# A change to a kernel

A Trainium2 kernel in raw Bass. Each change is traced through the code before it is run; then its result is given, and at the end why.

## The inputs

From the reference program:

~~~python
D_MODEL = 1024
BATCH = 1
SEQ = 1024
DEPTH = 1
HEAD_DIM = 64
NSA_HEADS = 4
NSA_KV_HEADS = 1
NSA_GROUP = NSA_HEADS // NSA_KV_HEADS
CMP_BLOCK = 32
CMP_STRIDE = 16
SEL_BLOCK = 32
SEL_TOPK = 4
WINDOW = 512
FORCE_SCORE = 1.0e4
S5_WIDTH = 256
S5_GROUP = 16
S5_GROUPS = S5_WIDTH // S5_GROUP
S5_STATE = 64
SB_HEADS = 4
D_FF = 2048
CONV_WIDTH = 3
Q_BLOCK = 128
NORM_EPS = 1e-6
NEG_INF = -1e30
N_BRANCHES = 3
NSA_Q = NSA_HEADS * HEAD_DIM
NSA_KV = NSA_KV_HEADS * HEAD_DIM
SB_WIDTH = SB_HEADS * HEAD_DIM
OFF_NSA_Q = 0
OFF_CMP = OFF_NSA_Q + NSA_Q
OFF_SEL = OFF_CMP + 2 * NSA_KV
OFF_WIN = OFF_SEL + 2 * NSA_KV
OFF_NSA_G = OFF_WIN + 2 * NSA_KV
OFF_S5 = OFF_NSA_G + NSA_HEADS * 3
OFF_SB = OFF_S5 + S5_WIDTH
OFF_MG = OFF_SB + 3 * SB_WIDTH
IN_COLS = OFF_MG + N_BRANCHES * D_MODEL
kernel_name = 'hybrid_nsa_s5_stickbreak_convffn'
~~~

The reference program's inputs, by name, type and shape:

~~~text
x: float32 [1, 1024, 1024]
norm_mix: float32 [1, 1024]
w_in: float32 [1, 1024, 4748]
nsa_q_gain: float32 [1, 64]
nsa_k_gain: float32 [1, 3, 64]
cmp_pe: float32 [1, 32, 64]
cmp_wk: float32 [1, 1, 32, 64, 64]
cmp_wv: float32 [1, 1, 32, 64, 64]
s5_a_re: float32 [1, 16, 64]
s5_a_im: float32 [1, 16, 64]
s5_log_dt: float32 [1, 16]
s5_b_re: float32 [1, 16, 64, 16]
s5_b_im: float32 [1, 16, 64, 16]
s5_c_re: float32 [1, 16, 16, 64]
s5_c_im: float32 [1, 16, 16, 64]
s5_d: float32 [1, 16, 16]
s5_w_glu: float32 [1, 256, 256]
w_br_nsa: float32 [1, 256, 1024]
w_br_s5: float32 [1, 256, 1024]
w_br_sb: float32 [1, 256, 1024]
w_out: float32 [1, 1024, 1024]
norm_ffn: float32 [1, 1024]
w_up: float32 [1, 1024, 4096]
conv_w: float32 [1, 3, 4096]
conv_b: float32 [1, 4096]
w_down: float32 [1, 2048, 1024]
~~~

## The kernel

This version passes the check below. Parts that the changes do not touch are left out, as marked.

~~~python
from contextlib import ExitStack
import concourse.bass as bass
from concourse import mybir
F32 = mybir.dt.float32
F32R = mybir.dt.float32r
BF16 = mybir.dt.bfloat16
I32 = mybir.dt.int32
ALU = mybir.AluOpType
ACT = mybir.ActivationFunctionType
AX = mybir.AxisListType
P = 128
D = 1024
L = 1024
KC = D // P
TB = L // P
HALF = 512
# ... lines 17 to 21 left out
FF = 2048
# ... lines 23 to 36 left out
PANELS = [("col", OFF_S5), ("col", OFF_S5 + P)]
# ... lines 38 to 47 left out
P_NSAMERGE = len(PANELS)
# ... lines 49 to 61 left out
def program(nc, x, norm_mix, w_in, nsa_q_gain, nsa_k_gain, cmp_pe, cmp_wk, cmp_wv,
# ... lines 63 to 65 left out
    with ctx:
        def sb(name, shape, dt=F32, at=ctx):
            return at.enter_context(nc.sbuf_tensor(name, shape, dt))
        def sem(name):
            return ctx.enter_context(nc.semaphore(name))
        ps = ctx.enter_context(nc.psum_tensor("ps", [P, 8, HALF], F32))
        hTh = sb("hTh", [P, KC, L], F32R)
        plain = ExitStack()
        low32 = sb("low32", [P, KC, L], at=plain)
        plain.close()
        hTl = sb("hTl", [P, KC, L], F32R)
# ... lines 77 to 90 left out
        gain2 = sb("gain2", [P, KC])
        minus_gain2 = sb("minus_gain2", [P, KC])
# ... lines 93 to 95 left out
        convw = sb("convw", [P, 3, 32])
# ... lines 97 to 108 left out
        arena2 = sb("arena2", [P, 2048], at=mix)
        arena3 = sb("arena3", [P, 4112], at=mix)
        branch = ExitStack()
        br_h = sb("br_h", [P, 2, L], F32R, at=branch)
        br_l = sb("br_l", [P, 2, L], F32R, at=branch)
        branch.close()
        work0 = sb("work0", [P, 4096], at=mix)
        mix.close()
# ... lines 117 to 122 stand in the diff
        plain.close()
        hxl = sb("hxl", [P, 12, HALF], F32R, at=ffn)
        ffn.close()
        down = ExitStack()
        sb("act_again", [P, 10, L], at=down)
        sb("conv_again", [P, 2, 2, L], at=down)
        act_back = sb("act_back", [P, 6, L], at=down)
# ... lines 130 to 136 stand in the diff
        uT = arena2[:, :].rearrange("p (a n) -> p a n", a=2)
# ... lines 138 to 244 left out
        def S(name):
            if name not in sems:
                sems[name] = sem(name)
            return sems[name]
# ... lines 249 to 266 left out
        landed, per_slot = [], [0, 0]
# ... lines 268 to 270 left out
        v_dram = nc.dram_tensor("v_down", (4, FF // 2, HALF), F32, kind="Internal").ap()
        act_dram = nc.dram_tensor("act_spill", (6, P, L), F32, kind="Internal").ap()
# ... lines 273 to 276 left out
        ROWS, PIECES = [], []
# ... lines 278 to 287 left out
        PV_OPS = [i for i, (row, *rest) in enumerate(PIECES) if ROWS[row][2] % 2]
        PV_EVEN = {i: PARTNER[ROWS[PIECES[i][0]][:2] + (ROWS[PIECES[i][0]][2] - 1,), PIECES[i][1]] for i in PV_OPS}
        PV_COUNT = {}
        for count, i in enumerate(PV_OPS):
# ... lines 292 to 314 left out
        for i in range(NPC + LAG_OUT + 1):
# ... lines 316 to 323 left out
            if i - LAG_PV in PV_EVEN:
                PLAN.append(("pv", i - LAG_PV))
            if i - LAG_OUT in N_END:
                PLAN.append(("o", N_END[i - LAG_OUT]))
# ... lines 328 to 336 stand in the diff
        DN_RIGHT = [("w", 1, 0), ("w", 0, 0), ("v", 0), ("v", 1), ("w", 1, 1), ("v", 2), ("v", 3)]
        DN_OUT = [(0, 0), (0, 0), (1, 1), (1, 0), (1, 0), (1, 1), (0, 1)]
        DN_GROUP = [0, 1, 0, 1, 0, 1, 1]
# ... lines 340 to 346 stand in the diff
        AT = {piece: n for n, piece in enumerate(STREAM)}
        whf, wlf, rawf = [x[:, :, :].rearrange("p a n -> p (a n)") for x in (wh, wl, raw)]
        def w_slot(n):
            s = (n + 2) % 5
            return slice(s * HALF, (s + 1) * HALF)
        def used(eng, n):
            j, i = STREAM[n]
            if j == "dn" and i % 8 == 7:
                eng.wait_ge(S("y_ready"), 4 * (i // 8 + 1))
            else:
                eng.wait_ge(S("fw_used"), len([1 for a, b in STREAM[:n + 1] if a != "dn" or b % 8 != 7]))
        def dn_consumed(eng, c):
# ... lines 359 to 377 stand in the diff
        RAW_SLOT = dict(zip(LOADS[:5], (2, 3, 4, 0, 1)))
        RAW_AFTER, RAW_COUNT, per = {}, {}, [16] * 5
        for n, piece in enumerate(LOADS):
            if n >= 5:
                step, old = FREED[n - 5]
# ... lines 383 to 403 stand in the diff
                k = 4 * ("n2", "s1", "s4").index(name) + kc
                return hxh[:, k, :], hxl[:, k, :]
            t = T0 if name in ("a11", "a12") else T1
            k = kc + 4 * (name in ("a12", "a22"))
# ... lines 408 to 425 left out
        def _(eng):
            def load_x(tiles):
                for t in tiles:
                    eng.dma_start(merged[:, t, :], x[0, t * P:(t + 1) * P, :]).then_inc(S(f"landed{t}"), 16)
# ... lines 430 to 433 left out
            def load(dst, src, name="const_in"):
                eng.dma_start(dst, src, allow_slow_non_contiguous=True).then_inc(S(name), 16)
# ... lines 436 to 445 left out
            def load_s5():
# ... lines 447 to 454 left out
                for ri, b in enumerate((s5_b_re, s5_b_im)):
                    load(braw[ri].rearrange("p (i c) -> p i c", c=16), b[0].rearrange("(i g) p c -> (g p) i c", g=2), "s5_in")
# ... lines 457 to 471 stand in the diff
                dst = raw[:, p % 2, :]
                landing = S(f"w_in{p % 2}")
                if kind == "col":
                    eng.dma_start(dst[:, 0:1024].rearrange("p (k n) -> p k n", k=KC),
# ... lines 476 to 521 left out
                if p == P_NSAPROJ + 2:
                    eng.wait_ge(S("pv_done"), NJ)
                    eng.dma_start(cmp_w[0:HD], cmp_wk[0, 0].rearrange("l d e -> d l e")).then_inc(S("cmpw_in"), 16)
# ... lines 525 to 534 stand in the diff
                        eng.dma_start(merged[:, 4 * hf:4 * hf + 4, :],
                                      x[0, hf * HALF:(hf + 1) * HALF, :].rearrange("(t p) d -> p t d", p=P)
                                      ).then_inc(S("x_again"), 16)
            def load_block(piece):
                j, name = piece
                if piece in RAW_AFTER:
                    eng.wait_ge(S("fw_split"), RAW_AFTER[piece])
                if j == "dn":
# ... lines 543 to 548 left out
                    dst = raw_block(piece)
                else:
# ... lines 551 to 553 left out
                    dst = raw_block(piece).rearrange("p (k n) -> p k n", k=4)
                eng.dma_start(dst, src).then_inc(S(f"landed{RAW_SLOT[piece]}"), 16)
            def load_res(i):
                g, hf = i // 2, i % 2
                eng.dma_start(res[g][:, 4 * hf:4 * hf + 4, :],
                              x2_dram[hf * HALF:(hf + 1) * HALF, g * HALF:(g + 1) * HALF]
                              .rearrange("(t p) d -> p t d", p=P)).then_inc(S("res_in" if i else "res_in0"), 16)
# ... lines 561 to 570 left out
            for piece in LOADS[5:]:
                load_block(piece)
                j, name = piece
                if name == "w11" and 3 <= j < 9:
                    eng.wait_ge(S("act_done"), j - 2)
                    eng.dma_start(act_dram[j - 3], act_slot(j - 3)).then_inc(S("act_out"), 16)
                if piece == ("dn", 0):
                    eng.wait_ge(S("v_saved"), 512)
                if piece == ("dn", 8):
                    used(eng, AT[15, 4])
                    eng.wait_ge(S("act_out"), 96)
                if j == "dn" and 8 <= name < 14:
                    eng.dma_start(act_back[:, name - 8, :], act_dram[name - 8]).then_inc(S(f"landed{5 + (name - 8) // 2}"), 16)
                if piece == ("dn", 15):
                    eng.wait_ge(S("act_done"), 16)
                    eng.wait_ge(S("x2_saved"), 32)
                if j == "dn" and name in (15, 19, 23, 27):
                    load_res({15: 0, 19: 3, 23: 2, 27: 1}[name])
            for m, g, hf in ((1, 0, 0), (4, 1, 0), (5, 1, 1)):
                eng.wait_ge(S("y_added"), 4 * (m + 1))
                eng.dma_start(out[0, hf * HALF:(hf + 1) * HALF, g * HALF:(g + 1) * HALF]
                              .rearrange("(t p) d -> p t d", p=P), res[g][:, 4 * hf:4 * hf + 4, :]
# ... lines 593 to 599 left out
        def _(eng):
            seq = [0]
            def then(ins):
                seq[0] += 1
                ins.then_inc(S("pool_seq"), 1)
                eng.wait_ge(S("pool_seq"), seq[0])
# ... lines 606 to 676 left out
                then(eng.memset(qT[64:65, :, h, :], SLOPES[h]))
# ... lines 678 to 693 stand in the diff
                    landed_block(eng, (j, "w12"))
                elif v == 2:
                    landed_block(eng, (j, "w22"))
                    eng.wait_ge(S("fw_split"), W_COUNT["low", AT[j, 2]])
                elif v == 4:
                    eng.wait_ge(S("fw_split"), W_COUNT["sum", j, 2])
                to, a, b = {1: (w11, w11, w12), 2: (w11, w11, w22), 3: (w12, w12, w22), 4: (w21, w11, w21)}[v]
                eng.tensor_tensor(to, a, b, ALU.add).then_inc(S("fw_split"), 1)
            def weight_low(n):
                eng.wait_ge(S("fw_hi"), n + 1)
                eng.tensor_tensor(wlf[:, w_slot(n)], raw_piece(n), whf[:, w_slot(n)].bitcast(F32), ALU.subtract
# ... lines 705 to 738 stand in the diff
            mm = eng.matmul
            def mm3(out_, ah, al, bh, bl, first, last):
                mm(out_, ah, bh, start=first, stop=False, skip_group_check=True)
                mm(out_, ah, bl, start=False, stop=False, skip_group_check=True)
                return mm(out_, al, bh, start=False, stop=last, skip_group_check=True)
            def norm_transposes(tag, hf, groups=range(KC)):
                eng.wait_ge(S("ident_ready"), 1)
# ... lines 746 to 752 stand in the diff
                        eng.wait_ge(S("x2_part"), TB + g + 1)
# ... lines 754 to 760 stand in the diff
                eng.wait_ge(S("w_split"), p + 1)
            def col_half(p, hf, bank, part=None, low=None):
                s = p % 2
                for kc in range(KC) if part is None else (2 * part, 2 * part + 1):
                    w = slice(kc * P, (kc + 1) * P)
                    t = slice(hf * HALF, (hf + 1) * HALF)
                    if low is not None:
                        eng.wait_ge(S("n1lo"), low + kc + 1)
# ... lines 769 to 772 left out
            def row_panels(p, bank_free):
                for i in range(2):
                    panel_ready(p + i)
                    s = (p + i) % 2
                    for b in range(4):
                        if i == 0:
                            bank_free(b)
                        for r in range(2):
                            tb = 2 * b + r
                            for k in range(4):
                                kc = 4 * i + k
# ... lines 784 to 1220 left out
            for g in range(2):
                for i in range(4):
# ... lines 1223 to 1225 left out
                    for tb in (4, 5, 6, 7, 0, 1, 2, 3) if g == 0 and i == 0 else range(TB):
# ... lines 1227 to 1236 left out
                        for k in range(2):
                            kc = 2 * i + k
                            eng.wait_ge(S("mT_lo"), kc + 1)
# ... lines 1240 to 1247 left out
            def up_product(j, i):
                n = AT[j, i]
                eng.wait_ge(S("fw_split"), W_COUNT["low", n])
# ... lines 1251 to 1272 stand in the diff
                eng.wait_ge(S("fw_split"), W_COUNT["low", n])
                if c % 2 == 0:
                    eng.wait_ge(S("dn_x"), f + 1)
                for tb in range(4):
# ... lines 1277 to 1282 left out
                    ins = mm3(ps[:, 4 * DN_GROUP[m] + tb, :], ah[:, c % 2, t], al[:, c % 2, t],
                              whf[:, w_slot(n)], wlf[:, w_slot(n)], m < 3 and kc == 0, kc == 7)
                    if kc == 7:
                        ins.then_inc(S("y_ready"), 1)
# ... lines 1287 to 1297 stand in the diff
                    up_product(j, i)
        @block.scalar
        def _(eng):
            seq = [0]
            def then(ins):
                seq[0] += 1
                ins.then_inc(S("act_seq"), 1)
                eng.wait_ge(S("act_seq"), seq[0])
# ... lines 1306 to 1317 left out
            def norm_high(tag, gain, hf):
                for g in range(hf * KC, hf * KC + KC):
                    c = g % KC
                    eng.wait_ge(S(tag + "ps"), g + 1)
                    eng.activation(hTh[:, c, hf * HALF:(hf + 1) * HALF], ps[:, n_bank(g), :], ACT.Copy,
                                   scale=gain[:, c:c + 1]).then_inc(S(tag + "hi"), 1)
            x_ready = lambda tb: eng.wait_ge(S(f"landed{tb}"), 16)
            norm_tiles("n1", x_ready, 0, 4)
            eng.wait_ge(S("gain_in"), 16)
            norm_high("n1", gain1, 0)
            norm_tiles("n1", x_ready, 4, TB)
            norm_high("n1", gain1, 1)
            def evac(m):
                t = slice(m % 2 * HALF, (m % 2 + 1) * HALF)
                if m < 4:
                    dst = uT[:, m // 2, t]
                elif m < 12:
                    dst = (qS if m < 8 else kS)[:, m // 2 % 2, t]
                else:
                    dst = vS[:, 2 * (m - 12):2 * (m - 12) + 2, :].rearrange("p a b -> p (a b)")
# ... lines 1338 to 1441 left out
            for op in PLAN:
# ... lines 1443 to 1483 left out
                elif kind == "tp":
                    eng.wait_ge(S("pT_ps"), n + 1)
                    if n >= 4:
                        eng.wait_ge(S("pv_nsa"), PV_COUNT[n - 4])
# ... lines 1488 to 1491 left out
                    eng.activation(pT_slot(n % 4, nb), src, ACT.Copy).then_inc(S("pT_read"), 1)
            def mixed_high(j):
                eng.wait_ge(S("merge_done"), 16 + 2 * j + 2)
                dst = first_h[:, j, :] if j < 3 else hTh[:, j, :]
                eng.activation(dst, merged[:, j, :], ACT.Copy, scale=0.5).then_inc(S("mT_hi"), 1)
# ... lines 1497 to 1504 left out
            def weight_high(n):
                j, i = STREAM[n]
                if n < 5:
                    eng.wait_ge(S("prod"), prod_after[NP - 2 + (n > 2)])
                else:
# ... lines 1510 to 1524 stand in the diff
                               ACT.Identity, bias=convb[:, j + 16 * k:j + 16 * k + 1],
                               scale=convw[:, 2, j + 16 * k:j + 16 * k + 1]).then_inc(S("tap2"), 1)
            def gelu(j):
                eng.wait_ge(S("up_read"), 2 * j + 1)
                eng.activation(conv[:, j % 2, 0, :], conv[:, j % 2, 0, :], GELU).then_inc(S("gelu_done"), 1)
            def copy_x(j, i):
                used(eng, AT[j, i])
                before = ADD_COUNT[j, 4 if i == 3 else i] - 1
                if before:
                    eng.wait_ge(S("up_add"), before)
# ... lines 1535 to 1542 stand in the diff
                m, u = f // 4, f % 4
                high = dn_split(f)[0]
                if m == 0:
                    used(eng, AT[15, u // 2])
                    eng.wait_ge(S("act_done"), 10 + 2 * u)
# ... lines 1548 to 1554 stand in the diff
                    eng.wait_ge(S("dn_sum"), DN_SUM[m] + u + 1)
                elif m == 5:
# ... lines 1557 to 1562 stand in the diff
            norm_tiles("n2", x2_ready, 0, 4)
# ... lines 1564 to 1608 stand in the diff
            tt, ts, stt = eng.tensor_tensor, eng.tensor_scalar, eng.scalar_tensor_tensor
            def then(ins):
                seq[0] += 1
                ins.then_inc(S("dve_seq"), 1)
                eng.wait_ge(S("dve_seq"), seq[0])
# ... lines 1614 to 1628 left out
            def norm_low(tag, gain, hf):
                for g in range(hf * KC, hf * KC + KC):
# ... lines 1631 to 1633 left out
                    stt(hTl[:, c, t], ps[:, n_bank(g), :], gain[:, c:c + 1], hTh[:, c, t].bitcast(F32),
                        ALU.mult, ALU.subtract).then_inc(S(tag + "lo"), 1)
# ... lines 1636 to 1640 left out
            norm_tiles("n1", 0, 4)
            norm_low("n1", gain1, 0)
            norm_tiles("n1", 4, TB)
# ... lines 1644 to 1869 left out
            def sb_o(g):
                h2, q = UNITS[g]
                dst = qS if g < 1 else mixT
                eng.tensor_copy(dst[:, h2 // 2, q * HALF:(q + 1) * HALF], ps[:, OUT_BANK[g], :]).then_inc(S("o_read"), 1)
# ... lines 1874 to 1894 left out
            for m in range(16, 22):
                p = P_NSAPROJ
                evac(m, prod_before(p) + m - 15 if m < 18 else prod_before(p + 2) + m - 17)
# ... lines 1898 to 1904 stand in the diff
# ... lines 1905 to 1923 left out
            ts(small[:, 0:48], small[:, 0:48], 1.0 / HD, EPS, ALU.mult, ALU.add).then_inc(S("qk_ms"), 1)
# ... lines 1925 to 1934 left out
            for b in range(4):
                eng.wait_ge(S("kT_ps"), b + 1)
                dst = kselT if b < 2 else kwinT
# ... lines 1938 to 2065 left out
            for k in range(2):
                then(eng.tensor_copy(br_h[:, k, :], mixT[:, k, :]))
                tt(br_l[:, k, :], mixT[:, k, :], br_h[:, k, :].bitcast(F32), ALU.subtract).then_inc(S("br_ready"), 1)
            def mixed_low(j):
                eng.wait_ge(S("mT_hi"), j + 1)
                high, low = (first_h[:, j, :], first_l[:, j, :]) if j < 3 else (hTh[:, j, :], hTl[:, j, :])
                stt(low, merged[:, j, :], 0.5, high.bitcast(F32), ALU.mult, ALU.subtract).then_inc(S("mT_lo"), 1)
# ... lines 2073 to 2087 left out
            norm_tiles("n2", 0, 4, lambda tb: x2_part(1, tb + 2))
            x2_part(1, 6)
# ... lines 2090 to 2118 stand in the diff
                eng.wait_ge(S("up_copied"), COPY_COUNT[j, {1: 1, 4: 3, 5: 5}[i]])
                to = ps[:, up_bank(j, {1: "c11", 4: "c12", 5: "c22"}[i]), :]
                tt(to, to, x_copy[:, :], ALU.add).then_inc(S("up_add"), 1)
            def taps(j, k):
# ... lines 2123 to 2127 left out
                stt(buf[:, 1:L], src[:, 0:L - 1], w(1), buf[:, 1:L], ALU.mult, ALU.add).then_inc(S("tap1"), 1)
                eng.wait_ge(S("tap1"), 2 * j + k + 1)
                stt(buf[:, 2:L], src[:, 0:L - 2], w(0), buf[:, 2:L], ALU.mult, ALU.add).then_inc(S("up_read"), 1)
            def ffn_pair(j):
                for k in range(2):
                    taps(j, k)
                eng.wait_ge(S("up_read"), 2 * j + 2)
                eng.wait_ge(S("gelu_done"), j + 1)
                if 2 <= j < 8:
                    eng.wait_ge(S("act_out"), 16 * (j - 1))
                tt(act_slot(j), conv[:, j % 2, 0, :], conv[:, j % 2, 1, :], ALU.mult).then_inc(S("act_done"), 1)
            eng.wait_ge(S("x2_saved"), 32)
            def dn_sum(f):
# ... lines 2141 to 2144 left out
                whole = dn_plain(f)
# ... lines 2146 to 2152 stand in the diff
                    ins = stt(whole, a11, -1.0, a22, ALU.mult, ALU.subtract)
# ... lines 2154 to 2157 left out
            def dn_low(f):
                high, low = dn_split(f)
                eng.wait_ge(S("dn_hi_x"), f + 1)
                src = dn_plain(f) if f // 4 in DN_SUM else dn_direct(f)
                tt(low, src, high.bitcast(F32), ALU.subtract).then_inc(S("dn_x"), 1)
            def dn_s3(u):
                a11, a12, a21, a22 = [act_part(k, hf, u) for hf in range(2) for k in range(2)]
                tt(a11, a11, a21, ALU.subtract).then_inc(S("dn_in_place"), 1)
            def dn_d(u):
                a11, a12, a21, a22 = [act_part(k, hf, u) for hf in range(2) for k in range(2)]
                tt(a12, a22, a12, ALU.subtract).then_inc(S("dn_in_place"), 1)
            def y_out(m):
                g, hf = DN_OUT[m]
                if m == 0:
                    eng.wait_ge(S("res_in0"), 16)
                elif m == 2:
                    eng.wait_ge(S("res_in"), 48)
                for tb in range(4):
                    eng.wait_ge(S("y_ready"), 4 * m + tb + 1)
                    eng.wait_ge(S("y_added"), 4 * m)
                    a = res[g][:, 4 * hf + tb, :]
                    tt(a, a, ps[:, 4 * DN_GROUP[m] + tb, :], ALU.subtract if g else ALU.add).then_inc(S("y_added"), 1)
# ... lines 2180 to 2193 stand in the diff
                if 8 <= f < 12:
# ... lines 2195 to 2202 left out
def kernel(**inputs):
# ... lines 2204 to 2209 left out
    for name in _INS:
        a = _np.ascontiguousarray(inputs[name])
        arrays[f"in_{name}"] = a
        args.append(nc.dram_tensor(f"in_{name}", a.shape, _mybir.dt.from_np(a.dtype), kind="ExternalInput").ap())
# ... lines 2214 to 2218 left out
~~~

## The check

Each version is built for the chip and then run in the instruction-level simulator with its race detector on. The run must end, and the outputs must be finite and agree with the reference within bounds. A version can fail by a data race, a semaphore race, a deadlock, NaN or inf, wrong values, a read of memory that it has not written, or a refusal by the build. The simulator fills memory that was never written with NaN and refuses most reads of bytes that still belong to an earlier tile.

## Change 1, to the kernel above

~~~diff
--- before.py
+++ after.py
@@ -117,6 +117,9 @@
         ffn = ExitStack()
         act = sb("act", [P, 10, L], at=ffn)
         conv = sb("conv", [P, 2, 2, L], at=ffn)
+        plain = ExitStack()
+        hxh32 = sb("hxh32", [P, 12, HALF], at=plain)
+        plain.close()
         hxh = sb("hxh", [P, 12, HALF], F32R, at=ffn)
         plain = ExitStack()
         hx32 = sb("hx32", [P, 12, HALF], at=plain)
@@ -130,7 +133,7 @@
         res1 = sb("res1", [P, TB, HALF], at=down)
         down.close()
         x_copy = small
-        vsum = [arena2[:, HALF * i:HALF * (i + 1)] for i in range(4)]
+        vsum = [[t[:, HALF * i:HALF * (i + 1)] for i in range(4)] for t in (arena2, arena3)]
         res = [conv[:, :, :, :].rearrange("p a b (c n) -> p (a b c) n", n=HALF), res1[:, :, :]]
         xn = [arena1[:, 1024 * i:1024 * (i + 1)] for i in range(6)]
         w_mix = {0: w_br_nsa, 1: w_br_s5, 2: w_br_sb}
@@ -328,9 +331,7 @@
             take = round(len(rest) / (NPC - i)) if i < NPC else 0
             PLAN += rest[:take]
             rest = rest[take:]
-        def n_bank(g, tag="n1"):
-            if tag == "n2" and g >= 8:
-                return (4, 6, 7, 3)[g % 4]
+        def n_bank(g):
             return g if g < 8 else 4 + g % 4
         UP_LEFT = ["a11", "a12", "s1", "n2", "s4", "s3", "a22"]
         DN_LEFT = ["a12", "a11", "s1", "n2", "s4", "s3", "a22"]
@@ -340,7 +341,7 @@
         DN_AFTER = {2: 0, 3: 1, 4: 2, 5: 3, 6: 5}
         DN_SUM = {2: 0, 3: 4, 4: 8}
         NPAIR, NPIECE = 28, 56
-        STREAM = [(0, 0), (0, 1), (1, 0), (0, 2), (0, 3), (0, 4), (1, 1), (0, 5), (1, 2), (0, 6), (1, 3), (1, 4)]
+        STREAM = [(0, i) for i in range(4)] + [(1, i) for i in range(5)]
         for j in range(2, 16):
             STREAM += [(j, 0), (j - 1, 5), (j, 1), (j - 1, 6), (j, 2), (j, 3), (j, 4)]
         STREAM += [("dn", 0), (15, 5), ("dn", 1), (15, 6)] + [("dn", c) for c in range(2, NPIECE)]
@@ -359,19 +360,23 @@
             used(eng, AT["dn", c])
         W_STEPS = []
         for n, (j, i) in enumerate(STREAM):
-            W_STEPS += [("sum", j, 2)] if i == 3 and j != "dn" else []
+            W_STEPS += [("sum", j, 2)] if i == 3 and j not in (0, "dn") else []
             W_STEPS += [("low", n)]
-            if j != "dn":
+            if j not in (0, "dn"):
                 W_STEPS += [("sum", j, 1)] if i == 1 else [("sum", j, 3), ("sum", j, 4)] if i == 4 else []
         W_COUNT = {step: k + 1 for k, step in enumerate(W_STEPS)}
-        LOADS = [(0, "w11"), (0, "w21"), (1, "w11"), (0, "w12"), (0, "w22")]
+        LOADS = [(0, "w11"), (0, "w21"), (0, "w12"), (0, "w22"), (1, "w11")]
         for j in range(1, 16):
             LOADS += [(j, "w21"), (j, "w12"), (j, "w22")] + ([(j + 1, "w11")] if j < 15 else [])
         LOADS += [("dn", c) for c in range(NPIECE)]
         FREED = []
+        UP_RAW = [["w11", "w21", "w12", "w22"]] + 15 * [["w11", "w21", "w11", "w11", "w22", "w12", "w21"]]
         for step in W_STEPS:
             if step[0] == "low":
                 j, i = STREAM[step[1]]
+                if j == 0:
+                    FREED.append((step, (0, UP_RAW[0][i])))
+                    continue
                 FREED += [(step, (j, i))] if j == "dn" else [(step, (j, {5: "w12", 6: "w21"}[i]))] if i in (5, 6) else []
             elif step[2] in (3, 4):
                 FREED.append((step, (step[1], {3: "w22", 4: "w11"}[step[2]])))
@@ -383,21 +388,21 @@
                 RAW_SLOT[piece], RAW_AFTER[piece] = RAW_SLOT[old], W_COUNT[step]
             per[RAW_SLOT[piece]] += 16
             RAW_COUNT[piece] = per[RAW_SLOT[piece]]
-        UP_RAW = ["w11", "w21", "w11", "w11", "w22", "w12", "w21"]
         def raw_block(piece):
             s = RAW_SLOT[piece]
             return rawf[:, s * HALF:(s + 1) * HALF]
         def raw_piece(n):
             j, i = STREAM[n]
-            return raw_block((j, i) if j == "dn" else (j, UP_RAW[i]))
+            return raw_block((j, i) if j == "dn" else (j, UP_RAW[j][i]))
         def landed_block(eng, piece):
             eng.wait_ge(S(f"landed{RAW_SLOT[piece]}"), RAW_COUNT[piece])
-        UP_ADDS = [(j, i) for j, i in STREAM if j != "dn" and i in (1, 4, 5)]
+        UP_ADDS = [(j, i) for j, i in STREAM if j not in (0, "dn") and i in (1, 4, 5)]
         ADD_COUNT = {piece: k + 1 for k, piece in enumerate(UP_ADDS)}
-        UP_COPIES = [(j, i) for j, i in STREAM if j != "dn" and i in (1, 2, 3, 5)]
+        UP_COPIES = [(j, i) for j, i in STREAM if j not in (0, "dn") and i in (1, 2, 3, 5)]
         COPY_COUNT = {piece: k + 1 for k, piece in enumerate(UP_COPIES)}
         def up_bank(j, name):
             return 4 * (j % 2) + {"c11": 0, "c21": 1, "c12": 2, "c22": 3}[name]
+        V_AFTER = {P_NSAMERGE + k: e for e, k in enumerate((1, 2, 3, 4, 5, 6, 10, 11))}
         T0, T1 = slice(0, HALF), slice(HALF, L)
         def h_block(name, kc):
             if name in ("n2", "s1", "s4"):
@@ -457,15 +462,17 @@
                 for ri, c in enumerate((s5_c_re, s5_c_im)):
                     load(craw[ri].rearrange("p (m s) -> p m s", m=2), c[0].rearrange("(m a) c s -> (a c) m s", m=2), "s5_in")
             def load_v(e):
-                if e:
-                    eng.wait_ge(S("v_saved"), 64 * e)
+                if e >= 8:
+                    return
+                if e >= 2:
+                    eng.wait_ge(S("v_saved"), 64 * (e - 1))
                 for i, (k, g) in enumerate(((0, 0), (0, 1), (1, 1), (1, 0))):
-                    eng.dma_start(vsum[i], w_down[0, k * D + e * P:k * D + (e + 1) * P, g * HALF:(g + 1) * HALF]
-                                  ).then_inc(S("v_in"), 16)
+                    eng.dma_start(vsum[e % 2][i], w_down[0, k * D + e * P:k * D + (e + 1) * P, g * HALF:(g + 1) * HALF]
+                                  ).then_inc(S(f"landed{5 + e % 2}"), 16)
             def save_v(e):
                 eng.wait_ge(S("v_sum"), 4 * (e + 1))
                 for i, v in enumerate((0, 2, 1, 3)):
-                    eng.dma_start(v_dram[v, e * P:(e + 1) * P, :], vsum[i]).then_inc(S("v_saved"), 16)
+                    eng.dma_start(v_dram[v, e * P:(e + 1) * P, :], vsum[e % 2][i]).then_inc(S("v_saved"), 16)
             for p, (kind, arg) in enumerate(PANELS):
                 if p >= 2:
                     eng.wait_ge(S("w_split"), p - 1)
@@ -525,10 +532,12 @@
                     eng.dma_start(cmp_w[HD:P], cmp_wv[0, 0].rearrange("l d e -> d l e")).then_inc(S("cmpw_in"), 16)
                 if p == P_NSAMERGE + 2:
                     eng.wait_ge(S("pT_ps"), NPC)
-                if P_NSAMERGE + 3 <= p < P_NSAMERGE + 11:
-                    save_v(p - P_NSAMERGE - 3)
-                if P_NSAMERGE + 2 <= p < P_NSAMERGE + 10:
-                    load_v(p - P_NSAMERGE - 2)
+                    eng.wait_ge(S("pv_nsa"), len(PV_OPS))
+                    load_v(0)
+                    load_v(1)
+                if p - 2 in V_AFTER:
+                    save_v(V_AFTER[p - 2])
+                    load_v(V_AFTER[p - 2] + 2)
                 if p == P_OUT + 3:
                     eng.wait_ge(S("mT_lo"), KC)
                     for hf in range(2):
@@ -678,16 +687,16 @@
             eng.memset(zero1[:, :], 0.0).then_inc(S("nsa_consts"), 1)
             eng.wait_ge(S("nsa_consts"), 1)
             def sum_v(e):
-                w11, w12, w22, w21 = vsum
-                eng.wait_ge(S("v_in"), 64 * (e + 1))
+                w11, w12, w22, w21 = vsum[e % 2]
+                eng.wait_ge(S(f"landed{5 + e % 2}"), 16 + 64 * (e // 2 + 1))
                 for i, (to, a, b) in enumerate(((w11, w11, w12), (w12, w12, w22), (w22, w11, w22), (w21, w22, w21))):
                     if i:
                         eng.wait_ge(S("v_sum"), 4 * e + i)
                     eng.tensor_tensor(to, a, b, ALU.add).then_inc(S("v_sum"), 1)
             for p in range(P_NSAPROJ + 9, NP):
                 split_panel(p)
-                if P_NSAMERGE + 1 <= p < P_NSAMERGE + 9:
-                    sum_v(p - P_NSAMERGE - 1)
+                if p in V_AFTER:
+                    sum_v(V_AFTER[p])
             def weight_sum(j, v):
                 w11, w12, w21, w22 = [raw_block((j, name)) for name in ("w11", "w12", "w21", "w22")]
                 if v == 1:
@@ -705,34 +714,30 @@
                                   ).then_inc(S("fw_split"), 1)
             def weight_piece(n):
                 j, i = STREAM[n]
-                if j != "dn" and i == 3:
+                if j not in (0, "dn") and i == 3:
                     weight_sum(j, 2)
                 weight_low(n)
-                if j != "dn" and i == 1:
+                if j not in (0, "dn") and i == 1:
                     weight_sum(j, 1)
-                if j != "dn" and i == 4:
+                if j not in (0, "dn") and i == 4:
                     weight_sum(j, 3)
                     weight_sum(j, 4)
             for n in range(3):
                 weight_piece(n)
-            eng.wait_ge(S("v_saved"), 512)
             for c in range(KC):
                 eng.wait_ge(S("n2lo"), c + 1)
                 eng.tensor_tensor(hx32[:, c if c < 4 else c + 4, :], hTh[:, c, T0].bitcast(F32),
                                   hTl[:, c, T0].bitcast(F32), ALU.add).then_inc(S("h_pool"), 1)
-            for n in (3, 4):
+                if c == 3:
+                    weight_piece(3)
+            for n in range(4, AT[1, 4]):
                 weight_piece(n)
             for c in range(4):
-                eng.wait_ge(S("n2hi"), 22 + 2 * c)
-                for k in (c, 8 + c):
-                    eng.tensor_tensor(hxl[:, k, :], hx32[:, k, :], hxh[:, k, :].bitcast(F32), ALU.subtract
-                                      ).then_inc(S("h_pool"), 1)
-            weight_piece(5)
-            for c in range(4):
-                eng.wait_ge(S("n2hi"), 29 + c)
-                eng.tensor_tensor(hTl[:, c, T1], low32[:, c, T1], hTh[:, c, T1].bitcast(F32), ALU.subtract
+                eng.wait_ge(S("n2hi"), 25 + c)
+                eng.wait_ge(S("n2lo"), 33 + c)
+                eng.tensor_tensor(hxl[:, c, :], hx32[:, c, :], hxh[:, c, :].bitcast(F32), ALU.subtract
                                   ).then_inc(S("h_pool"), 1)
-            for n in range(6, len(STREAM)):
+            for n in range(AT[1, 4], len(STREAM)):
                 weight_piece(n)
         @block.tensor
         def _(eng):
@@ -746,7 +751,7 @@
                 for c in groups:
                     g = hf * KC + c
                     if tag == "n2" and g >= 8:
-                        eng.wait_ge(S("n2lo"), (5, 7, 8, 8, 9, 10, 11, 12)[g - 8])
+                        eng.wait_ge(S("n2lo"), (5, 6, 7, 8, 10, 12, 15, 16)[g - 8])
                     elif g >= 8:
                         eng.wait_ge(S(tag + "lo"), g - 3)
                     elif tag == "n2":
@@ -754,7 +759,7 @@
                     for k in range(4):
                         t = 4 * hf + k
                         eng.wait_ge(S(tag + "xn"), t + 1)
-                        ins = eng.transpose(ps[:, n_bank(g, tag), k * P:(k + 1) * P],
+                        ins = eng.transpose(ps[:, n_bank(g), k * P:(k + 1) * P],
                                             xn[t % 6][:, c * P:(c + 1) * P], ident[:, :])
                     ins.then_inc(S(tag + "ps"), 1)
             def panel_ready(p):
@@ -1251,22 +1256,32 @@
                 bank = up_bank(j, ("c21", "c11", "c12", "c21", "c12", "c21", "c21")[i])
                 if j >= 2 and i < 3:
                     eng.wait_ge(S("up_read"), 2 * (j - 2) + 1 + (i == 2))
-                if j == 1 and i in (1, 2):
-                    eng.wait_ge(S("n2lo"), 28 + i)
+                if j == 1 and i < 3:
+                    eng.wait_ge(S("n2lo"), (26, 25, 27)[i])
                 if i >= 3:
                     eng.wait_ge(S("up_copied"), COPY_COUNT[j, {3: 1, 4: 2, 5: 3, 6: 5}[i]])
                 for kc in range(4):
-                    if j == 0:
-                        if i < 2:
-                            eng.wait_ge(S("n2lo"), max(2, 4 * i + kc + 1))
-                        elif i in (2, 6):
-                            eng.wait_ge(S("n2lo"), 19 + 3 * kc if i == 2 else 29 + kc)
-                        else:
-                            eng.wait_ge(S("h_pool"), {3: 9 + 2 * kc, 4: 10 + 2 * kc, 5: 17 + kc}[i])
+                    if j == 1 and i in (2, 4, 5):
+                        eng.wait_ge(S("n2lo"), {2: 29, 4: 41, 5: 37}[i] + kc)
+                    elif j == 1 and i == 3:
+                        eng.wait_ge(S("h_pool"), 9 + kc)
                     ah, al = h_block(UP_LEFT[i], kc)
                     w = slice(w_slot(n).start + kc * P, w_slot(n).start + (kc + 1) * P)
                     ins = mm3(ps[:, bank, :], whf[:, w], wlf[:, w], ah, al, kc == 0 and i < 3, kc == 3)
                 ins.then_inc(S("fw_used"), 1)
+            def plain_half(k, hf):
+                for kc in range(KC):
+                    n = AT[0, 2 * k + kc // 4]
+                    if hf == 0 and kc % 4 == 0:
+                        eng.wait_ge(S("fw_split"), W_COUNT["low", n])
+                    if k == 0:
+                        eng.wait_ge(S("n2lo"), (9, 11, 13, 14, 17, 18, 19, 20)[kc] if hf else kc + 1)
+                    t = T1 if hf else T0
+                    w = slice(w_slot(n).start + kc % 4 * P, w_slot(n).start + (kc % 4 + 1) * P)
+                    ins = mm3(ps[:, 2 * k + hf, :], whf[:, w], wlf[:, w], hTh[:, kc, t], hTl[:, kc, t],
+                              kc == 0, kc == KC - 1)
+                    if hf and kc % 4 == 3:
+                        ins.then_inc(S("fw_used"), 1)
             def dn_piece(c):
                 n, m, kc, f = AT["dn", c], c // 8, c % 8, c // 2
                 ah, al = dn_split(f)
@@ -1287,11 +1302,13 @@
                 if kc < 7:
                     ins.then_inc(S("fw_used"), 1)
             norm_transposes("n2", 0)
-            up_product(0, 0)
+            plain_half(0, 0)
             norm_transposes("n2", 1, range(4))
-            up_product(0, 1)
+            plain_half(1, 0)
             norm_transposes("n2", 1, range(4, KC))
-            for j, i in STREAM[2:]:
+            plain_half(0, 1)
+            plain_half(1, 1)
+            for j, i in STREAM[4:]:
                 if j == "dn":
                     dn_piece(i)
                 else:
@@ -1510,15 +1527,18 @@
                     used(eng, n - 5)
                 if j == "dn":
                     landed_block(eng, (j, i))
-                elif i in (0, 1, 4):
-                    landed_block(eng, (j, UP_RAW[i]))
+                elif j == 0 or i in (0, 1, 4):
+                    landed_block(eng, (j, UP_RAW[j][i]))
                 else:
                     eng.wait_ge(S("fw_split"), W_COUNT["sum", j, {2: 1, 3: 2, 5: 3, 6: 4}[i]])
                 eng.activation(whf[:, w_slot(n)], raw_piece(n), ACT.Copy).then_inc(S("fw_hi"), 1)
             def conv_first(j, k):
                 u = j % 2
-                used(eng, AT[j, 6])
-                eng.wait_ge(S("up_add"), ADD_COUNT[j, 5 if k else 1])
+                if j:
+                    used(eng, AT[j, 6])
+                    eng.wait_ge(S("up_add"), ADD_COUNT[j, 5 if k else 1])
+                else:
+                    used(eng, AT[0, 1 + 2 * k])
                 if j >= 2:
                     eng.wait_ge(S("act_done"), j - 1)
                 eng.activation(conv[:, u, k, :], ps[:, 4 * u + 2 * k:4 * u + 2 * k + 2, :].rearrange("p a b -> p (a b)"),
@@ -1535,8 +1555,8 @@
                 eng.activation(x_copy[:, :], ps[:, up_bank(j, "c21"), :], ACT.Copy).then_inc(S("up_copied"), 1)
             def copy_z(j):
                 used(eng, AT[j, 2])
-                if j < 2:
-                    eng.wait_ge(S("n2lo"), 32 - j)
+                if j == 1:
+                    eng.wait_ge(S("n2lo"), 28)
                 eng.activation(ps[:, up_bank(j, "c22"), :], ps[:, up_bank(j, "c12"), :], ACT.Copy
                                ).then_inc(S("up_copied"), 1)
             def dn_high(f):
@@ -1548,7 +1568,7 @@
                 elif m == 1:
                     used(eng, AT[15, 5 + u // 2])
                     if u < 3:
-                        eng.wait_ge(S(f"landed{5 + u}"), 48)
+                        eng.wait_ge(S(f"landed{5 + u}"), 304 if u < 2 else 48)
                 else:
                     dn_consumed(eng, 2 * (f - 8) + 1)
                 if m in DN_SUM:
@@ -1557,6 +1577,13 @@
                     eng.wait_ge(S("dn_in_place"), u + 1)
                 src = dn_plain(f) if m in DN_SUM else dn_direct(f)
                 eng.activation(high, src, ACT.Copy).then_inc(S("dn_hi_x"), 1)
+            def h_high(g):
+                eng.wait_ge(S("n2ps"), g + 1)
+                eng.activation(hTh[:, g % KC, T1], ps[:, n_bank(g), :], ACT.Copy, scale=gain2[:, g % KC:g % KC + 1]
+                               ).then_inc(S("n2hi"), 1)
+            def h_plain(g):
+                eng.activation(hx32[:, g - 4, :], ps[:, n_bank(g), :], ACT.Copy, scale=gain2[:, g - KC:g - KC + 1]
+                               ).then_inc(S("n2hi"), 1)
             x2_ready = lambda tb: eng.wait_ge(S("x2_part"), TB + tb + 1)
             for n in range(3):
                 weight_high(n)
@@ -1564,45 +1591,56 @@
             norm_high("n2", gain2, 0)
             weight_high(3)
             norm_tiles("n2", x2_ready, 4, TB)
+            for g, plain_too in ((8, True), (9, True), (10, False), (11, False)):
+                h_high(g)
+                if plain_too:
+                    h_plain(g)
+            h_plain(10)
+            h_plain(11)
+            for g in range(12, 16):
+                h_high(g)
+            weight_high(4)
+            weight_high(5)
             eng.wait_ge(S("v_saved"), 512)
-            for c in range(KC):
-                eng.wait_ge(S("n2ps"), KC + c + 1)
-                dst = hx32[:, 4 + c, :] if c < 4 else hTh[:, c, T1]
-                eng.activation(dst, ps[:, n_bank(KC + c, "n2"), :], ACT.Copy, scale=gain2[:, c:c + 1]
-                               ).then_inc(S("n2hi"), 1)
             for c in range(4):
-                eng.wait_ge(S("n2lo"), 13 + c)
+                eng.wait_ge(S("n2lo"), 21 + c)
                 eng.activation(hxh[:, 4 + c, :], hx32[:, 4 + c, :], ACT.Copy).then_inc(S("n2hi"), 1)
-            weight_high(4)
+            weight_high(6)
             for c in range(4):
-                for k, count in ((c, 17 + 3 * c), (8 + c, 18 + 3 * c)):
-                    eng.wait_ge(S("n2lo"), count)
-                    eng.activation(hxh[:, k, :], hx32[:, k, :], ACT.Copy).then_inc(S("n2hi"), 1)
-            weight_high(5)
+                eng.wait_ge(S("n2lo"), 25 + c)
+                eng.activation(hxh[:, c, :], hx32[:, c, :], ACT.Copy).then_inc(S("n2hi"), 1)
+            weight_high(7)
+            used(eng, AT[0, 2])
             for c in range(4):
-                eng.wait_ge(S("n2lo"), 9 + c)
-                eng.activation(hTh[:, c, T1], low32[:, c, T1], ACT.Copy).then_inc(S("n2hi"), 1)
+                eng.activation(hTh[:, c, T1], hxh32[:, 8 + c, :], ACT.Copy).then_inc(S("n2hi"), 1)
+            weight_high(8)
             eng.wait_ge(S("const_in"), 16 * 9)
-            for n in range(6, len(STREAM)):
+            conv_first(0, 0)
+            conv_first(0, 1)
+            for c in range(4):
+                eng.wait_ge(S("n2lo"), 37 + c)
+                eng.activation(hxh[:, 8 + c, :], hx32[:, 8 + c, :], ACT.Copy).then_inc(S("n2hi"), 1)
+            for n in range(9, len(STREAM)):
                 weight_high(n)
-                for done in (0, 1) if n == 6 else (n - 5,):
-                    j, i = STREAM[done]
-                    if j != "dn" and i in (1, 3, 5):
-                        copy_x(j, i)
-                    if j != "dn" and i == 2:
-                        copy_z(j)
-                    if done and STREAM[done - 1] in [(a, 6) for a in range(16)]:
-                        gelu(STREAM[done - 1][0])
-                    if j != "dn" and i == 6:
-                        conv_first(j, 0)
-                        conv_first(j, 1)
-                    if j == 15 and 1 <= i < 4:
-                        dn_high(i - 1)
+                j, i = STREAM[n - 5]
+                if j != "dn" and i in (1, 3, 5):
+                    copy_x(j, i)
+                if j != "dn" and i == 2:
+                    copy_z(j)
+                if (j, i) == (1, 4):
+                    gelu(0)
+                if n - 5 in [AT[a, 6] + 1 for a in range(1, 16)]:
+                    gelu(STREAM[n - 6][0])
+                if j != "dn" and i == 6:
+                    conv_first(j, 0)
+                    conv_first(j, 1)
+                if j == 15 and 1 <= i < 4:
+                    dn_high(i - 1)
                 j, c = STREAM[n]
                 if j == "dn" and c in (7, 8, 9, 10, 12):
                     dn_high({7: 3, 8: 4, 9: 5, 10: 6, 12: 7}[c])
-                if j == "dn" and c >= 13 and c % 2 and (c + 3) // 2 < NPAIR:
-                    dn_high((c + 3) // 2)
+                if j == "dn" and c >= 11 and c % 2 and (c + 5) // 2 < NPAIR:
+                    dn_high((c + 5) // 2)
         @block.vector
         def _(eng):
             seq = [0]
@@ -1898,7 +1936,7 @@
                 if m == 17:
                     eng.wait_ge(S("const_in"), 16 * 9)
                     then(ts(minus_gain2[:, :], gain2[:, :], -1.0, None, ALU.mult))
-                    then(ts(convw[:, :, 16:32], convw[:, :, 16:32], -1.0, None, ALU.mult))
+                    then(ts(convw[:, :, 17:32], convw[:, :, 17:32], -1.0, None, ALU.mult))
                     eng.wait_ge(S("main_free"), 18)
                     for b in range(2):
                         ins = tt(cmp_in[:, 16 * b:16 * b + 16, :],
@@ -2090,29 +2128,50 @@
             x2_part(1, 7)
             norm_low("n2", gain2, 0)
             norm_tiles("n2", 4, TB)
+            def h_low(g, high):
+                eng.wait_ge(S("n2hi"), high)
+                stt(hTl[:, g % KC, T1], ps[:, n_bank(g), :], gain2[:, g % KC:g % KC + 1],
+                    hTh[:, g % KC, T1].bitcast(F32), ALU.mult, ALU.subtract).then_inc(S("n2lo"), 1)
+            def h_s3(g, plain_done):
+                c = g - KC
+                eng.wait_ge(S("n2hi"), plain_done)
+                eng.wait_ge(S("h_pool"), c + 1)
+                stt(hxh32[:, 8 + c, :], ps[:, n_bank(g), :], minus_gain2[:, c:c + 1], hx32[:, c, :],
+                    ALU.mult, ALU.add).then_inc(S("n2lo"), 1)
+            eng.wait_ge(S("v_saved"), 512)
+            h_low(8, 9)
+            h_s3(8, 10)
+            h_low(9, 11)
+            h_s3(9, 12)
+            h_low(10, 13)
+            h_low(11, 14)
+            h_s3(10, 15)
+            h_s3(11, 16)
+            for g in range(12, 16):
+                h_low(g, g + 5)
             for c in range(4):
-                eng.wait_ge(S("n2hi"), 9 + c)
-                eng.wait_ge(S("h_pool"), c + 1)
-                stt(low32[:, c, T1], ps[:, n_bank(8 + c, "n2"), :], minus_gain2[:, c:c + 1], hx32[:, c, :],
-                    ALU.mult, ALU.add).then_inc(S("n2lo"), 1)
-            for c in range(4):
-                eng.wait_ge(S("n2hi"), 13 + c)
-                stt(hx32[:, 4 + c, :], ps[:, n_bank(12 + c, "n2"), :], gain2[:, 4 + c:5 + c], hx32[:, 4 + c, :],
+                stt(hx32[:, 4 + c, :], ps[:, n_bank(12 + c), :], gain2[:, 4 + c:5 + c], hx32[:, 4 + c, :],
                     ALU.mult, ALU.subtract).then_inc(S("n2lo"), 1)
             for c in range(4):
-                eng.wait_ge(S("n2lo"), 13 + c)
-                stt(hx32[:, c, :], hx32[:, c, :], -1.0, hx32[:, 4 + c, :], ALU.mult, ALU.subtract
-                    ).then_inc(S("n2lo"), 1)
-                eng.wait_ge(S("n2lo"), 17 + 3 * c)
+                stt(hx32[:, c, :], ps[:, n_bank(12 + c), :], minus_gain2[:, 4 + c:5 + c], hxh32[:, 8 + c, :],
+                    ALU.mult, ALU.subtract).then_inc(S("n2lo"), 1)
+            for c in range(4):
+                eng.wait_ge(S("n2hi"), 21 + c)
+                tt(hxl[:, 4 + c, :], hx32[:, 4 + c, :], hxh[:, 4 + c, :].bitcast(F32), ALU.subtract
+                   ).then_inc(S("n2lo"), 1)
+            for c in range(4):
+                eng.wait_ge(S("n2lo"), 25 + c)
                 eng.wait_ge(S("h_pool"), 5 + c)
                 stt(hx32[:, 8 + c, :], hx32[:, c, :], -1.0, hx32[:, 8 + c, :], ALU.mult, ALU.subtract
                     ).then_inc(S("n2lo"), 1)
-                eng.wait_ge(S("n2hi"), 17 + c)
-                tt(hxl[:, 4 + c, :], hx32[:, 4 + c, :], hxh[:, 4 + c, :].bitcast(F32), ALU.subtract
+            for c in range(4):
+                eng.wait_ge(S("n2hi"), 29 + c)
+                tt(hTl[:, c, T1], hxh32[:, 8 + c, :], hTh[:, c, T1].bitcast(F32), ALU.subtract
                    ).then_inc(S("n2lo"), 1)
-            for c in range(4, KC):
-                stt(hTl[:, c, T1], ps[:, n_bank(8 + c, "n2"), :], gain2[:, c:c + 1], hTh[:, c, T1].bitcast(F32),
-                    ALU.mult, ALU.subtract).then_inc(S("n2lo"), 1)
+            for c in range(4):
+                eng.wait_ge(S("n2hi"), 33 + c)
+                tt(hxl[:, 8 + c, :], hx32[:, 8 + c, :], hxh[:, 8 + c, :].bitcast(F32), ALU.subtract
+                   ).then_inc(S("n2lo"), 1)
             def up_add(j, i):
                 if i == 4:
                     used(eng, AT[j, i])
@@ -2146,7 +2205,7 @@
                 dn_consumed(eng, 2 * (f - 8) + 1)
                 if m == 2:
                     if u < 3:
-                        eng.wait_ge(S(f"landed{5 + u}"), 48)
+                        eng.wait_ge(S(f"landed{5 + u}"), 304 if u < 2 else 48)
                     ins = tt(whole, a22, a21, ALU.subtract)
                 elif m == 3:
                     eng.wait_ge(S("dn_in_place"), u + 1)
@@ -2180,14 +2239,16 @@
             for n, (j, i) in enumerate(STREAM[:AT["dn", 2]]):
                 if (j, i) in ADD_COUNT:
                     up_add(j, i)
+                if (j, i) == (1, 1):
+                    ffn_pair(0)
                 if j != "dn" and i == 6:
                     ffn_pair(j)
-                if j == 15 and 2 <= i < 5:
-                    dn_low(i - 2)
+                if j == 15 and 1 <= i < 4:
+                    dn_low(i - 1)
             dn_low(3)
             for f in range(4, NPAIR):
-                if f >= 11 and f % 4 == 3:
-                    y_out((f - 11) // 4)
+                if f >= 10 and f % 4 == 2:
+                    y_out((f - 10) // 4)
                 if 8 <= f + 1 < NPAIR:
                     dn_sum(f + 1)
                 dn_low(f)
~~~

### Trace

1. Hunks in order.
- Allocation: new name `hxh32` over `hxh`'s bytes as F32.
- `vsum`: two sets, in arena2 and arena3.
- `n_bank`: loses its tag; groups 8..15 use banks 4..7.
- STREAM, W_STEPS, LOADS, FREED, UP_RAW: block 0 has four plain pieces and no sums.
- UP_ADDS, UP_COPIES: skip block 0. `V_AFTER` is new.
- `load_v`/`save_v`/`sum_v`: double-buffered, on `landed5` and `landed6` in place of `v_in`.
- Pool: pieces and hxl order change, and its `v_saved` wait goes.
- Tensor: `n2lo` waits, `plain_half`, new order.
- Scalar: `conv_first(0)` split, `h_high`/`h_plain`, new counts, gelu and dn_high placement.
- Vector: convw negation from 17, `h_low`/`h_s3`, new n2lo order, ffn_pair(0), dn_low placement.

2. STREAM by hand: n=0..3 are (0,0..3); n=4..8 are (1,0..4); then (2,0) is 9, (1,5) 10, (2,1) 11, (1,6) 12, (2,2) 13. Old length 12 minus three block-0 pieces is 9, so `("dn",0)` moves equally everywhere. W_STEPS: low0..low3 are counts 1..4, low4 is 5, low5 (1,1) is 6, sum(1,1) 7, low6 8, sum(1,2) 9, low7 10, low8 11, sum(1,3) 12, sum(1,4) 13. Pool executes the same order: `weight_piece(0..2)`, 3 after c==3, then 4..7, then AT[1,4]=8 onward. All increments of `fw_split` are on Pool, in this order.

3. Raw slots: LOADS[:5] are (0,w11),(0,w21),(0,w12),(0,w22),(1,w11) in slots 2,3,4,0,1. UP_RAW[0] is w11,w21,w12,w22, so the pieces read in that order. `plain_half(k)` uses AT[0,2k+kc//4]: k=0 takes w11 then w21, k=1 w12 then w22. With w11/w21 being row halves of the first 1024 inputs and w12 the second column group, this matches left operand rows kc 0..7. FREED: low0 frees (0,w11), low1 w21, low2 w12, low3 w22; LOADS[5..8] are (1,w21),(1,w12),(1,w22),(2,w11). Can the load overwrite a raw block still being read by Scalar? `weight_low` waits `fw_hi >= n+1`, so the split completes after the high copy. Closed. For block 1, w11 is freed at sum 4, which reads w11 last, and low8 precedes it; fine. Does Pool's sum(1,2) wait for landing of w22? `landed_block(eng,(j,"w22"))` stands. (1,w21) for sum 4: weight_high of (1,1) waits it, and Pool low5 waits fw_hi.

4. Weight slots, five deep: `weight_high(n)` for n>=5 calls `used(eng,n-5)`, waiting fw_used for the count of pieces through n-5. fw_used increments: plain_half with hf=1 at kc 3 and 7, giving pieces 0,1 then 2,3. Scalar: weight_high(4) has n<5, its own `prod` wait. weight_high(5) waits piece 0 used, that is plain_half(0,1) kc=3. That needs n2lo 9,11,13,14 and fw_split low0. weight_high(6) needs piece 1: n2lo 17..20. Both come before anything later from Scalar.

5. n2hi and n2lo numbering. n2hi: 8 from norm_high; h_high8=9, h_plain8=10, 9: 11,12; h_high10=13, 11=14; h_plain10=15, 11=16; h_high12..15=17..20; hxh 4..7 =21..24; hxh 0..3 =25..28; hTh T1 =29..32; hxh 8..11=33..36. n2lo: 8; low8=9, s3_8=10, low9=11, s3_9=12, low10=13, low11=14, s3 10,11=15,16; low12..15=17..20; hx32[4+c]=21..24; hx32[c]=25..28; hxl[4+c]=29..32; hx32[8+c]=33..36; hTl=37..40; hxl[8+c]=41..44. Vector's waits 9..16 and g+5=17..20 agree, as does Tensor's plain table (9,11,13,14,17..20). Scalar's waits 21+c, 25+c, 37+c agree, and Pool's n2hi 25+c, n2lo 33+c agree.

6. PSUM banks for transposes: bank of g=8 is 4. Groups 8..11 overwrite groups 4..7 after n2lo 5..8; 12 (bank 4) after 10 (s3_8), 13 after 12, 14 after 15, 15 after 16. h_plain8 is n2hi 10, waited on by s3_8. All readers of 8..11 precede. Does plain_half(0,0) in bank 0 overwrite group 0? It waits n2lo kc+1, only 1 at kc=0; low of group 0 follows n2hi 1, so bank 0 is free. plain_half(1,0) in bank 2 comes after kc waits 8. plain_half(0,1) bank 1, plain_half(1,1) bank 3: also after 8. Banks 4..7 are then block 1's: up_bank(1,c21)=5, c11=4, c12=6, c22=7.

7. Which readers remain on banks 4..7? hx32[4+c] (21..24) and hx32[c] (25..28) read banks 4..7 for groups 12..15. Block 1: i=0 writes bank 5 after n2lo 26 (c=1); i=1 bank 4 after 25; i=2 bank 6 after 27. copy_z(1) writes bank 7 after 28. Scalar's h_high for these is before n2lo 17..20. Closed.

8. Operand readiness in block 1. "a11" and "a12" read hTh T0, which must still be plain; T0 is not rewritten. s1 (i=2) uses k=4+kc of hxh/hxl: n2lo 29+kc, hxl[4+kc]. n2 (i=3) k=kc: h_pool 9+kc, Pool's hxl[c] after the eight hx32 sums. s4 (i=4) k=8+kc: 41+kc. s3 (i=5) is hTh T1 c 0..3: 37+kc. a22 (i=6) uses T1 with kc+4: n2lo 20 already passed. Each low is after its high.

9. Algebra: h_pool writes hx32[c] for c<4 as a11 row and hx32[c+4] for c>=4 (a12). h_plain writes a21 into hx32[4+c]. s3 = -a21+hx32[c] = a11-a21. hx32[4+c] = a22 - a21. Before the change: the old hx32[4+c] likewise a22-a21, named s-something in slot 4+c. Old hx32[c] = -a11-(a22-a21) = a21-a22-a11; new: -a22 - (a11-a21), the same. Old hx32[8+c] = -hx32[c]-a12, unchanged. s3 old is low32 = a11-a21, the same.

10. hxh32 aliasing: s3 goes to `hxh32[:, 8+c]`, bytes of hxh[8+c], and Scalar later writes hxh[8+c] after n2lo 37+c, which is hTl[c], the last reader of hxh32[8+c] (Scalar's own hTh copy earlier, and n2lo 37+c waits n2hi 29+c). The hx32[c] op at 25+c reads it earlier. Is that s3 value complete on the same engine? `h_s3(11)` (16) to hx32[c] (25+c): Vector has waited n2hi 17..20 by then, which Scalar raises after n2ps 13..16, whose transposes waited n2lo 10, 12, 15, 16. hx32[4+c] in place: the 21+c op reads h_plain via n2hi 10..16 waited already. hx32[8+c] waits n2lo 25+c and h_pool 5+c.

11. Does hx32[c] overwrite (25+c) race Pool or Scalar? h_s3 read it earlier on Vector, and Scalar's hxh[c] follows 25+c. Does h_plain write hx32[g-4]=4..7 before Pool touches 8..11? Disjoint. Pool reads hx32[c] (hxl[c]) only after n2lo 33+c, while hx32[c] has no later writer. Good.

12. hTh T1 rewrite by Scalar for c 0..3: readers are plain_half(0,1) and (1,1) on kc 0..3; `used(eng, AT[0,2])` waits fw_used 3, incremented at kc=3 of plain_half(1,1). hTl's Vector write follows n2hi 29+c, after that wait. Also h_low reads hTh much earlier. Scalar's copy reads hxh32[8+c] with no n2lo wait in that loop, but n2lo 25+c was waited above (28 > 16). Closed.

13. Is there a circular wait? used(AT[0,2]) on Scalar needs low2 and fw_split, then plain_half(1,1); plain_half(1,0) needs low2 and low3 (fw_split 3,4), needing weight_high(3), issued before norm_tiles second half. Pool's piece 3 sits after h_pool c==3, needing n2lo 4, available from norm_low half 0. weight_high(7) needs piece 2, weight_high(8) piece 3, both plain. weight_high(6) is (1,2): waits sum(1,1), count 7, on Pool: low4, low5 need fw_hi 5,6, issued. weight_high(7) is (1,3): sum(1,2), count 9, needs low6 and landed (1,w12), (1,w22), loaded after low1 and low2 respectively. Pool pieces 4..7 complete before its hxl loop; low7 needs fw_hi 8, which needs hxh[c] from n2lo 25+c, not Pool's hxl. n2lo 33+c needs n2lo 25+c and h_pool 5+c, not Pool's hxl. Then conv_first(0) waits piece 3. weight_high(8) (1,4) raw w22. weight_high(9) (2,0) needs piece 4 used, (1,0): n2lo 26. (2,w11) is loaded at LOADS[8] after low3. No cycle.

14. x_copy and up_copied for block 1: loop n=9.. handles STREAM[n-5] from n-5=4, (1,0). (1,1) copy_x, n=10: needs piece 5. weight_high(10) is (1,5), waits sum(1,3), count 12, Pool low8: fw_hi 9. Copies of (1,1),(1,2),(1,3) are counts 1..3; ADD_COUNT(1,1)=1. Vector's ffn_pair(0) follows up_add(1,1), which waits up_copied 1 at n=10; gelu(0) at (1,4), n=13. ffn_pair(0) waits gelu_done 1. At n=13 Scalar first needs weight_high(13) = (2,2): sum(2,1), used(8) = (1,4). Piece (1,4) waits up_copied COPY_COUNT[1,2], set at n=11, n2lo 44. Vector's n2lo ops precede its loop. gelu(0) waits `up_read` 1 from taps(0,0), issued on Vector. (2,0),(2,1) wait up_read 1, and (2,2) up_read 2, both from taps before gelu. Closed.

15. conv_first(0,k) reads banks 2k,2k+1, `used(AT[0,1+2k])`. Its Tap2 uses convw index j+16k; sign: block 0's second half formerly came out negated like the other blocks', hence convw 16..31 negated. For block 0 plain, column 16 must not be negated, hence `17:32`. Biases are untouched. `taps` weights use convw in its left-out w; consistent.

16. Does conv, act or hxh32 overlap arena2/arena3 while v sums are saved? Vector and Scalar wait v_saved 512 before hx32/hxh writes: Scalar's h_plain writes hx32 BEFORE `v_saved` 512. Pool's hx32 writes also lost it. So does hx32 overlap arena2/arena3? Previously Pool and Scalar waited 512 when vsum was in arena2, and Pool wrote hx32 after that wait. Order at stack: mix holds ..., arena2 8192 B, arena3 16448 B, work0 16384 B; ffn starts at mix's base: act 40960 B, conv 16384 B, hxh 24576 B, hx32 24576 B. What else lies in mix before arena2 is in left-out lines (arena1 has at least 6144 words, 24576 B). arena2 lies before arena3; if hxh (57344..81920 B from the base) covers the v sums in arena2/3, the waits on the writers of hxh and hxh32 (Vector before h_s3, Scalar before hxh) are exactly right, while hx32 (81920 up) would lie above the v sums. The placement of the waits matches this, but the sizes deciding it are not printed.

17. v ring: load_v(0), load_v(1) at p=P_NSAMERGE+2 after pv_nsa complete, since arena3 presumably holds pT. sum_v(e) at split p=P_NSAMERGE+k; save_v(e) at p-2 with load_v(e+2) behind `v_saved >= 64*(e+1)`. All saves through e are then complete, and save e+1 is not yet issued, so the count is exact. `landed5` wait: 16+64*(e//2+1): x loads gave 16 on landed0..7. e=6: 16+256=272; act_back then adds 32: 304, matching two loads per semaphore. u=2 uses landed7: 16+32=48. Closed. V_AFTER's largest k is 11, so save is at P_NSAMERGE+13; whether P_NSAMERGE+13 is below the panel count is not printed, and k jumps 6 to 10. If skipped the v_saved 512 would hang; the panel loop covers row panels of three merges and the output, so it is expected to be present.

18. arena2 holds uT and arena3 other branch data; whether their last readers end before P_NSAMERGE+2 rests on the left-out lines. The added wait covers pT readers. The gap at k=7..9 delays only loads e=7 etc.; harmless.

19. Tail: dn_high `c>=11` with (c+5)//2: c=11 gives 8, 13 gives 9, up to f=27 at c=49; the list covers 3..7, so f runs once each. dn_high(8) reads dn_sum through Vector's `dn_sum(f+1)` at f=7, after dn_low(7), needing dn_hi_x 8: dn_high(7) at c=12, but dn_high(8) is now at c=11, BEFORE dn_high(7).

20. Correction test: the old rule was c>=13, (c+3)//2: c=13 gives 8. New c=11: (16)//2=8; c=12 gives 7. Scalar at n=AT[dn,11] issues dn_high(8): `dn_consumed(eng, 1)` passes in time, then m=2 in DN_SUM: waits `dn_sum >= DN_SUM[2]+0+1 = 1`. Who increments dn_sum first? Vector at f=7: `if 8 <= f + 1 < NPAIR: dn_sum(f + 1)` precedes `dn_low(f)`. So dn_sum(8) is issued after dn_low(6), which needs dn_hi_x 7, dn_high(6) at c=10. Thus dn_sum(8) does not need dn_high(7). But dn_high(7) then counts as the ninth dn_hi_x increment, and dn_low(7) waits dn_hi_x 8, met by dn_high(8): dn_low(7) would read `high` of 7 before it is written, with no order.

21. Is f=8 the true first? `(c + 5) // 2` at c=11 is 8, with c odd and c%2 true; 8 < 28. c=12: dict gives 7. So dn_low(7): `wait_ge(S("dn_hi_x"), 8)` is met after dn_high(0..6) and dn_high(8), eight increments, and Vector subtracts dn_split(7)[0] while Scalar may write it in dn_high(7). At dn_high(8) itself, does anything block it on f=7? dn_consumed(1) concerns dn pieces 0,1. On Vector dn_sum(8) needs landed5 304, dn_consumed and left-out lines 2141..2144.

22. Scalar after dn_high(8): next is weight_high(AT[dn,12]), with used and landing waits, then dn_high(7). Vector sits at dn_low(7), released by increment 8 from dn_high(8), and runs at once. It reads high of 7 unordered with the writer. Tensor waits dn_x 8 for pair 7, then reads a low formed from old high bytes. Nothing else orders it.

23. Weighing: the pieces numbering, PSUM banks and v ring all agree; hx32's overlap rests on unseen sizes. The reordered dn_high(8) before dn_high(7) breaks the counted `dn_hi_x`, leaving Vector's read and Scalar's write of pair 7's high unordered. The forecast is a data race there, ahead of wrong values.

Verdict before the run: it fails with a data race (chance of passing: 12 in 100).

### Result

The version failed with a data race.

~~~text
PsumBankConflict: PSUM bank conflict (core 0): DVE READ(ps) and the earlier Activation READ(ps) both use PSUM bank 4, partitions 0-31, and nothing orders them: the earlier instruction is Activation instruction #520 and engine DVE is only synchronized with Activation instructions through #519.
Prior Instruction I-10588 : ACT Activation out=[dt.float32@hx32_set+2048:[[6144, 128], [1, 512]]] in=[dt.float32@ps_set+2048:[[4096, 128], [1, 512]], 0, dt.float32@gain2_set:[[8, 128], [1, 1]], 0] func=ActivationFunctionType.Copy  update:S[n2hi]++1
Current Instruction I-13602 : DVE TensorScalarPtr wait:S[n2hi]>=9 out=[dt.float32r@hTl_set+512:[[8192, 128], [1, 512]]] in=[dt.float32@ps_set+2048:[[4096, 128], [1, 512]], dt.float32@gain2_set:[[8, 128], [1, 1]], dt.float32@hTh_set+512:[[8192, 128], [1, 512]]] op0=AluOpType.mult reverse0=False op1=AluOpType.subtract reverse1=False apply_transpose=False is_tensor_scalar_addr=False is_scalar_tensor_tensor=True is_tensor_tensor_scan=False negate_second_output=False  update:S[n2lo]++1
~~~

## Trying a fix

In the message, Activation #520 (I-10588) is h_plain(8). It reads bank 4 into hx32 and raises n2hi to 10. DVE I-13602 is h_low(8, 9). It waits only for count 9, from h_high(8), so both engines may read bank 4 together. The Trainium skill's PSUM page counts two reads as a collision. The change's second Scalar read per group set this off. h_low(9, 11), h_low(10, 13) and h_low(11, 14) likewise miss h_plain at 12, 15 and 16. Vector must wait for those counts; Scalar's order can stay.

Steps 20 to 22 find a separate slip: dn_high(8) at c=11 precedes dn_high(7) at c=12, satisfying dn_low(7)'s wait for dn_hi_x 8 too early. Moving 7 to c=11 restores the counted order.

~~~diff
--- before.py
+++ after.py
@@ -1638,6 +1638,6 @@
                     dn_high(i - 1)
                 j, c = STREAM[n]
-                if j == "dn" and c in (7, 8, 9, 10, 12):
-                    dn_high({7: 3, 8: 4, 9: 5, 10: 6, 12: 7}[c])
+                if j == "dn" and c in (7, 8, 9, 10, 11):
+                    dn_high({7: 3, 8: 4, 9: 5, 10: 6, 11: 7}[c])
                 if j == "dn" and c >= 11 and c % 2 and (c + 5) // 2 < NPAIR:
                     dn_high((c + 5) // 2)
@@ -2140,10 +2140,10 @@
                     ALU.mult, ALU.add).then_inc(S("n2lo"), 1)
             eng.wait_ge(S("v_saved"), 512)
-            h_low(8, 9)
+            h_low(8, 10)
             h_s3(8, 10)
-            h_low(9, 11)
+            h_low(9, 12)
             h_s3(9, 12)
-            h_low(10, 13)
-            h_low(11, 14)
+            h_low(10, 15)
+            h_low(11, 16)
             h_s3(10, 15)
             h_s3(11, 16)
~~~

Counts 10, 12, 15 and 16 put both Scalar reads of each bank before Vector's. Scalar reaches them needing only n2ps through 12, whose transposes need n2lo through 8, so no cycle appears. Increment order is unchanged. At c=11 the use of (15, 6) has already been waited for, so dn_high(7) adds no new dependency there. The remaining risk is hx32 overlapping arena bytes before v_saved reaches 512, or a fault in left-out lines that the first one hid. Chance of passing: 77 in 100.

The patched version passed the check.

The passing run confirms that bank 4's fault is gone and that the check finds no other behind it; the patched version was not run on a chip. Only groups 8 to 11 had a second Scalar read; groups 12 to 15 have one each. The patch cures the fault. The `dn_high(7)` hunk rests on the trace, since no run tested it alone. The counts give up the overlap of `h_low` with the second Scalar read. `h_low(10, 15)` also waits for `h_high(11)` on bank 7, because Scalar's order was kept.

## Why change 1 failed

The rule is that any two engines' accesses to one PSUM bank and quadrant need an order, reads against reads included.

In the earlier passing kernel, Scalar read the bank of each group from 8 to 15 once, and Vector waited for that read.

A chip can be harmed too, where the two reads overlap in time: the Trainium skill's PSUM page measures ScalarE-read with VectorE-read raising `PSUM_COLLISION`, with wrong data.

The trace in hindsight. The outcome was reached by a wrong cause. The trace blamed `dn_high(8)` ahead of `dn_high(7)`; the run stopped earlier, at bank 4.

Step 6 noted that `h_plain8 is n2hi 10, waited on by s3_8`, but tested only later writes that reuse a bank (transposes and `plain_half`), not the read in `h_low(8, 9)`. Step 23 is false where it says that the PSUM banks agree: bank 4 had two unordered readers.

Step 19 is false where it puts Vector's `dn_sum(8)` after `dn_low(7)`: the loop issues `dn_sum(f + 1)` first, as step 20 says. The rest of the order in steps 19 to 22 does follow from the printed lines (eight increments from 0..6 and 8), though step 22 passes over left-out lines; no run showed its race. The patched version issues 7 before 8 at c=11, so it lacks that order.

Steps 16, 17 and 18 rested on left-out lines. Step 18 is also false where it says that the gap at k=7..9 delays the load of e=7: `load_v(7)` follows `save_v(5)` at `P_NSAMERGE + 8`, and the gap holds back the sums and saves of e=6 and e=7.

To carry over. When a change adds a second PSUM read on one engine, check that each access of another engine to the same bank and quadrant is ordered before or after each of the two reads, since read against read also collides. Here, with Scalar's order kept, that meant waiting for the count of the second read.
